# A change to a kernel

A Trainium2 kernel in raw Bass. Each change is traced through the code before it is run; then its result is given, and at the end why.

## The inputs

From the reference program:

~~~python
D_MODEL = 1024
BATCH = 1
SEQ = 256
DEPTH = 1
N_HEADS_DIL = 6
N_HEADS_MOBA = 6
N_HEADS_MEM = 4
N_HEADS_MIX = N_HEADS_DIL + N_HEADS_MOBA + N_HEADS_MEM
HEAD_DIM = D_MODEL // N_HEADS_MIX
W_DIL = N_HEADS_DIL * HEAD_DIM
W_MOBA = N_HEADS_MOBA * HEAD_DIM
W_MEM = N_HEADS_MEM * HEAD_DIM
MIX_WIDTH = W_DIL + W_MOBA + W_MEM
IN_WIDTH = 3 * W_DIL + 3 * W_MOBA + W_MEM
DIL_CONFIGS = ((128, 1), (512, 4), (2048, 16))
BAND_BLOCK = 128
MOBA_BLOCK = 256
MOBA_TOPK = 3
MOBA_QBLOCK = 128
MEM_LEN = 256
PEER_HEADS = 8
PEER_NKEYS = 128
PEER_EXPERTS = PEER_NKEYS * PEER_NKEYS
PEER_TOPK = 16
PEER_DKEY = 256
PEER_CHUNK = 128
RMS_EPS = 1e-6
NEG_INF = -1e30
DEPTH_2 = 2
CHUNK = 64
Q_BLOCK = 128
EPS = 1e-6
HEAD_DIM_2 = 64
FOX_HEADS = 8
FOX_W = FOX_HEADS * HEAD_DIM_2
SB_HEADS = 8
SB_W = SB_HEADS * HEAD_DIM_2
MLA_HEADS = 8
MLA_Q_RANK = 384
MLA_KV_RANK = 256
MLA_NOPE = 64
MLA_ROPE = 32
MLA_V = 64
MLA_W = MLA_HEADS * MLA_V
ROPE_BASE = 10000.0
N_BRANCH = 3
def setup_inputs(seed=0):
    out = dict(first_inputs(seed))
    for name, value in second_inputs(seed + 1).items():
        if name != "x":
            out[name + "_2"] = value
    return out
def setup_inputs(seed=0):
    import zlib
    import numpy as np
    out = dict(_drawn_inputs(seed))
    spreads = {}
    factors = {'qg_dil': 4.753,
     'kg_dil': 4.646,
     'qg_moba': 3.911,
     'kg_moba': 4.167,
     'qg_mem': 4.331,
     'kg_mem': 3.908,
     'g_memtok': 3.229,
     'og_dil': 3.725,
     'og_moba': 3.534,
     'og_mem': 4.26,
     'g_ffn': 2.944,
     'g_mix_2': 2.832,
     'b_ada_2': 5.403,
     'g_mla_q_2': 8.0,
     'w_mla_uq_2': 2.874,
     'g_mla_kv_2': 8.0}
    for name, (base, spread) in spreads.items():
        noise = np.random.default_rng([zlib.crc32(name.encode()), seed]).standard_normal(out[name].shape)
        drawn = base * np.exp(spread * noise) if base else spread * noise
        out[name] = jnp.asarray(drawn.astype(out[name].dtype))
    for name, factor in factors.items():
        out[name] = (out[name] * factor).astype(out[name].dtype)
    return out
~~~

## The kernel

This version passes the check below. Parts that the changes do not touch are left out, as marked.

~~~python
import math
from contextlib import ExitStack
import numpy as np
import concourse.bass as bass
from concourse import mybir
F32 = mybir.dt.float32
F32R = mybir.dt.float32r
U32 = mybir.dt.uint32
I32 = mybir.dt.int32
ALU = mybir.AluOpType
ACT = mybir.ActivationFunctionType
AX_X = mybir.AxisListType.X
P = 128
D = 1024
DC = D // P
S = 256
HD = 64
EPS = 1e-6
NEG = -1e30
SCALE = 1.0 / math.sqrt(HD)
MLA_SCALE = 96 ** -0.5
NLAYER = 2
FT = 22
NKEY = 128
LOWEST = -3.0e38
RING = 6
W_IN_QK, W_IN_V, MEM_K, MEM_V, W_OUT1, PEER_Q = 14, 8, 2, 2, 8, 16
ADA = 48
PEER_SLOTS = 2 * NKEY
# ... lines 30 to 38 stand in the diff
PEER_HALVES = 2 * PEER_SLOTS
L_QL, L_KVL, L_F, L_KR, L_FQK, L_FV, L_SQK, L_SV, L_UQ, L_UK, L_UV, L_GATE, L_WO, L_OUT, L_FFN, L_SLOTS = (
    int(x) for x in np.cumsum([0, 3, 2, 1, 2, 8, 4, 8, 4, 4, 2, 2, 24, 12, 8, 3 * FT]))
R_F, R_FQK, R_FV, R_KR, R_QL, R_KVL, R_SQK = (int(x) for x in np.cumsum([0, 1, 8, 4, 2, 3, 2]))
LAYER_ROWS = [r + j for r, n in ((R_QL, 3), (R_KVL, 2), (R_F, 1), (R_KR, 2), (R_FQK, 8), (R_FV, 4),
# ... lines 44 to 51 stand in the diff
def slot_of_half(h):
    return h // 2 if h < LH_GATE else L_GATE + (h - LH_GATE) // 2
def half_width(h):
    return 32 if h // 2 == L_F else 512
LT_QL, LT_KVL, LT_F, LT_KR, LT_FQK, LT_FV, LT_SQK, LT_SV, LT_UQ, LT_UK, LT_UV, LT_GATE, L_TILES = (
    int(x) for x in np.cumsum([0, 3, 2, 1, 2, 8, 2, 8, 2, 8, 4, 2, 24]))
assert L_TILES % 2 == 0
N_X, N_MEM, N_GROUP, N_PEER, N_LAYER, L_NORMS = 0, 1, 2, 5, 6, 1
W_MIX, W_FFN, L_WIDE = 0, 1, 2
HEADS1, HEADS2, SBH = 16, 16, 8
FOX, BREAK, LATENT = range(3)
UNITS = [(r // 2, 2 * k + r % 2) for k in range(4) for r in range(6)]
# ... lines 64 to 71 left out
C_ONES, C_BONES, C_IDENT, C_TRI, C_CAUS, C_CHNK, C_SB01, C_SBNEG, C_IOTA, C_IOTA16, C_INV, C_KEEP = (
    int(x) for x in np.cumsum([0, 128, 128, 128, 128, 384, 384, 384, 384, 128, 16, 2]))
E_DIST, E_LOGM, E_COLS = 0, 384, 768
def shape_constants():
# ... lines 76 to 82 left out
    def rows(f):
# ... lines 84 to 114 left out
SLOPES = [2.0 ** (-8.0 * n / 12) for n in range(1, 13)]
DIL_SLOPES, MOBA_SLOPES = SLOPES[0::2], SLOPES[1::2]
V_GMIX, V_GMEM, V_GQK, V_OG, V_GFFN, V_C, V_GFIN, V_B2, V_LAYER = (
# ... lines 118 to 120 left out
VN = V_LAYER + NLAYER * VL_COLS
def build(nc, stream, consts, early, vecs, x_in, mem_in, keys_in, pos_in, cond_in, sel_in, ada_in, out):
    with ExitStack() as ctx:
        def sb(name, shape, dt=F32):
            return ctx.enter_context(nc.sbuf_tensor(name, shape, dt))
        def sem(name):
            return ctx.enter_context(nc.semaphore(name))
        ring = sb("ring", [P, RING, 1024])
        xT = sb("xT", [P, DC, S])
        uT_at = nc.sbuf_base
        uT = sb("uT", [P, DC, S])
        cst = sb("cst", [P, C_KEEP])
        vec = sb("vec", [P, VN])
# ... lines 134 to 136 left out
        cosT = sb("cosT", [P, S])
        sinT = sb("sinT", [P, S])
# ... lines 139 to 142 left out
        part_hi = sb("part_hi", [P, 4, 512], F32R)
        lo_at = nc.sbuf_base
        part_lo = sb("part_lo", [P, 4, 512], F32R)
        w_hi = sb("w_hi", [P, 2, S], F32R)
        w_lo = sb("w_lo", [P, 2, S], F32R)
        roots = sb("roots", [P, 2, 512])
        root, rstd = roots[:, 0, :], roots[:, 1, :]
# ... lines 150 to 153 left out
        arena = sb("arena", [P, NKEY * S])
# ... lines 155 to 172 left out
        erl = cut(E_COLS)
        memT = cut(DC, S)
        bias = cut(12, 384)
        qk = cut(16, S)
        pairsq = cut(8, 512)
        v_dil = cut(2, 384)
        v_moba = cut(2, 384)
        v_mem = cut(2, 256)
# ... lines 181 to 207 left out
        G = arena[:, :].rearrange("p (i t) -> p i t", i=NKEY)
# ... lines 209 to 237 left out
        merged = uq
# ... lines 239 to 243 left out
        assert cut.at <= NKEY * S - 8 * P
        y_hi = nc.alloc_sbuf_tensor_at("y_hi", [P, 12, S], F32R, offset=arena_at + 4 * y_at)
        y_lo = nc.alloc_sbuf_tensor_at("y_lo", [P, 12, S], F32R, offset=arena_at + 4 * kr_at)
        m_hi = nc.alloc_sbuf_tensor_at("m_hi", [P, DC, S], F32R, offset=arena_at + 4 * fqk_at)
        m_lo = nc.alloc_sbuf_tensor_at("m_lo", [P, DC, S], F32R, offset=arena_at + 4 * sqk_at)
        sq_latent = sc_sb[:, 0:2, :].rearrange("p a b -> p (a b)").rearrange("p (a b) -> p a b", b=S)
        sq_kv = sc_sb[:, 2:3, :].rearrange("p a b -> p (a b)").rearrange("p (a b) -> p a b", b=S)
        tab = oT[:, 0:5, :]
# ... lines 252 to 257 stand in the diff
        TRI = cst[:, C_TRI:C_TRI + P]
        loaded = [sem(f"slot{i}_loaded") for i in range(RING)]
        slot_begun = sem("slot_begun")
# ... lines 261 to 267 left out
        u_ready = sem("normed_ready")
        psq_ready = sem("pair_squares_ready")
        psum_ready = sem("pair_sums_ready")
        proot_ready = sem("pair_roots_ready")
        pnorm_ready = sem("pair_normed")
        tile_full = sem("tile_full")
        tile_out = sem("tile_evicted")
# ... lines 275 to 297 left out
        half_begun = sem("half_slot_begun")
        hi_ready = sem("high_parts_ready")
        lo_ready = sem("low_parts_ready")
# ... lines 301 to 305 left out
        mod_ready = sem("mod_ready")
        acc_zero = sem("acc_zero")
        a_full = sem("expert_act_full")
# ... lines 309 to 315 stand in the diff
        cum_ready = sem("cum_ready")
        cq_ready = sem("latents_normed")
        rot_ready = sem("rotated_ready")
        gate_ready = sem("gates_ready")
        x_chunk = sem("residual_chunk_ready")
# ... lines 321 to 329 left out
        mhi_chunk = sem("merged_high_chunk_ready")
        mlo_chunk = sem("merged_low_chunk_ready")
# ... lines 332 to 339 left out
        merged_ready = sem("merged_ready")
# ... lines 341 to 354 left out
        def _(sp):
            sp.dma_start(xT[:, :, :], x_in).then_inc(in_loaded, 16)
            sp.dma_start(cst[:, :], consts).then_inc(in_loaded, 16)
            sp.dma_start(vec[:, :], vecs).then_inc(in_loaded, 16)
            sp.dma_start(memT, mem_in).then_inc(in_loaded, 16)
            sp.dma_start(erl, early).then_inc(in_loaded, 16)
            sp.dma_start(cond[:, :], cond_in).then_inc(in_loaded, 16)
            sp.dma_start(pos_i[:, :], pos_in).then_inc(in_loaded, 16)
# ... lines 363 to 369 stand in the diff
            sp.wait_ge(mix_taken, M_OUT1)
            sp.dma_start(keysT, keys_in).then_inc(keys_loaded, 16)
            def refill(it, s, row):
                sp.wait_ge(slot_begun, it * RING + (s + 2 - RING))
                sp.dma_start(ring[:, s, :], stream[row]).then_inc(loaded[s], 16)
# ... lines 375 to 398 left out
            with sp.Fori(0, NLAYER) as l:
                for n in range(L_SLOTS):
                    sp.wait_ge(slot_begun, l * L_SLOTS + (S_LAYER + n + 2 - RING))
                    sp.dma_start(ring[:, n % RING, :], stream[l * L_SLOTS + (S_LAYER + LAYER_ROWS[n])])\
                        .then_inc(loaded[n % RING], 16)
            for half in range(2):
                sp.wait_ge(fin_ready, half * 4 + 4)
                sp.dma_start(out[:, half * 4:half * 4 + 4, :], uT[:, half * 4:half * 4 + 4, :]).then_inc(stored, 16)
            sp.wait_ge(stored, 32)
        @block.tensor
        def _(pe):
            def slot(n, uses=0):
                pe.wait_ge(loaded[n % RING], (uses + (n // RING + 1)) * 16)
                return ring[:, n % RING, :]
            def free_bank(t, more=0):
                if not isinstance(more, int) or t >= 2:
                    pe.wait_ge(tile_out, more + (t - 1))
                return bank[t % 2]
            def linear(n, t, src, kc, uses=0, more=0, width=P):
                w = slot(n, uses)
                b = free_bank(t, more)
                for c in range(kc):
                    m = pe.matmul(b[0:width, 0:S], w[:, c * width:(c + 1) * width], src[:, c, :],
                                  start=c == 0, stop=c == kc - 1)
                    if c == 0:
                        m.then_inc(slot_begun, 1)
                m.then_inc(tile_full, 1)
                return m
            def tokens_major(n, t, src, kc, per, width, uses=0, more=0):
                for c in range(kc):
                    if c % per == 0:
                        w = slot(n + c // per, uses)
                    if c == 0:
                        pe.wait_ge(tile_out, more + t) if (t or not isinstance(more, int)) else None
                    for tt in range(2):
                        m = pe.matmul(bank[(t + tt) % 2][:, 0:width], src[:, c, tt * P:(tt + 1) * P],
                                      w[:, (c % per) * width:(c % per + 1) * width],
                                      start=c == 0, stop=c == kc - 1)
                        if c % per == 0 and tt == 0:
                            m.then_inc(slot_begun, 1)
                m.then_inc(tile_full, 2)
# ... lines 440 to 486 left out
                    if 0 <= a - 3:
                        values(a - 3)
            pe.wait_ge(in_loaded, 112)
# ... lines 490 to 508 stand in the diff
                qt, kt, _, _, _, h = heads1[a]
                p0 = (h % 2) * HD
                return [(lambda q: qk[p0:p0 + HD, qt, q * P:(q + 1) * P], qk[p0:p0 + HD, kt, :])]
            attention([(h[3], h[4], h[5]) for h in heads1], 0, 0, kind1)
            for g, chunks in enumerate((3, 3, 2)):
                square_sum(N_GROUP + g, chunks)
            pe.wait_ge(og_ready, 1)
            def mix(n, j, src, kc, c0=0, uses=0, more=0, base=0):
# ... lines 517 to 519 left out
                for c in range(kc):
                    m = pe.matmul(bank[4 + j % 2][:, 0:S], w[:, (c0 + c) * P:(c0 + c + 1) * P], src[:, c, :],
                                  start=c == 0, stop=c == kc - 1)
                    if c == 0 and c0 == 0:
                        m.then_inc(slot_begun, 1)
# ... lines 525 to 528 left out
            pe.wait_ge(u_ready, 3)
# ... lines 530 to 532 left out
            pe.wait_ge(tile_out, T_KEYS)
# ... lines 534 to 546 left out
            def passes(h, before, outs, u, l, fresh=None, width=P, **flags):
                pe.wait_ge(lo_ready, before + (h + 1))
                for c in range(4):
                    cc = (h % 2) * 4 + c
                    hi = part_hi[:, h % 4, c * width:(c + 1) * width]
                    lo = part_lo[:, h % 4, c * width:(c + 1) * width]
                    o, first, last = outs(cc)
                    if fresh is not None:
                        pe.wait_ge(fresh[0], fresh[1] + (cc + 1))
                    m = pe.matmul(o, hi, u(cc), start=first, stop=False, **flags)
                    if c == 0 and h % 2 == 0:
                        m.then_inc(slot_begun, 1)
                    m = pe.matmul(o, hi, l(cc), start=False, stop=False, **flags)
                    if c == 0:
                        m.then_inc(half_begun, 1)
                    m = pe.matmul(o, lo, u(cc), start=False, stop=last, **flags)
                return m
            def expert_act(i, k, turns, slots=12):
                more = turns * 6
                if not isinstance(more, int) or i >= 2:
                    pe.wait_ge(gelu_done, more + i)
                for h in (2 * k, 2 * k + 1):
                    m = passes(h, turns * (2 * slots), lambda c: (bank[i % 2][:, 0:S], c == 0, c == DC - 1),
# ... lines 570 to 579 stand in the diff
            for i in range(6):
                expert_act(i, i, 0)
            with pe.Fori(1, AHEAD // 6 - 1) as it:
                for r in range(6):
# ... lines 584 to 607 left out
            with pe.Fori(0, AHEAD // 12) as it:
# ... lines 609 to 612 left out
            with pe.Fori(0, (NKEY - AHEAD - 2) // 6) as it:
                for r in range(1, 7):
                    expert_act(AHEAD + r, 2 * AHEAD + 2 * r - 1, it)
                    expert_sum(AHEAD + r - 1, 2 * AHEAD + 2 * r, it)
            i, k = NKEY - 1, 2 * (NKEY - AHEAD - 1)
# ... lines 618 to 623 stand in the diff
                def square_chunk(c, w):
                    pe.wait_ge(sq_chunk, wide + (w * DC + c + 1))
                    m = pe.matmul(bank[2][:, 0:S], ONES, sq[:, c, :], start=c == 0, stop=c == DC - 1)
                    if c == DC - 1:
                        m.then_inc(wide_sum, 1)
                def project(n, t, fresh=None, width=P):
                    b = free_bank(T_LAYER + t, tiles)
                    for h in (2 * n, 2 * n + 1):
                        m = passes(h, before, lambda c: (b[0:width, 0:S], c == 0, c == DC - 1),
                                   lambda c: u_hi[:, c, :], lambda c: u_lo[:, c, :], fresh, width)
                    m.then_inc(tile_full, 1)
                def project_tokens(n, t):
                    pe.wait_ge(tile_out, tiles + (T_LAYER + t))
                    for c in range(DC):
                        h = 2 * n + c
                        pe.wait_ge(lo_ready, before + (h + 1))
                        hi, lo = part_hi[:, h % 4, :], part_lo[:, h % 4, :]
                        for tt in range(2):
                            o, rows = bank[(t + tt) % 2][:, :], slice(tt * P, (tt + 1) * P)
                            m = pe.matmul(o, u_hi[:, c, rows], hi, start=c == 0, stop=False)
                            if tt == 0 and h % 2 == 0:
                                m.then_inc(slot_begun, 1)
                            m = pe.matmul(o, u_lo[:, c, rows], hi, start=False, stop=False)
                            if tt == 0:
                                m.then_inc(half_begun, 1)
# ... lines 649 to 673 left out
                for j in range(8):
                    w = slot(S_LAYER + L_UQ + j // 2, uses)
                    b = free_bank(T_LAYER + LT_UQ + j, tiles)
                    for c in range(3):
                        m = pe.matmul(b[:, 0:S], w[:, ((j % 2) * 3 + c) * P:((j % 2) * 3 + c + 1) * P], qlT[:, c, :],
                                      start=c == 0, stop=c == 2)
                        if c == 0 and j % 2 == 0:
                            m.then_inc(slot_begun, 1)
                    m.then_inc(tile_full, 1)
                for j in range(4):
                    w = slot(S_LAYER + L_UK + j // 2, uses)
                    b = free_bank(T_LAYER + LT_UK + j, tiles)
                    for c in range(2):
                        m = pe.matmul(b[:, 0:S], w[:, ((j % 2) * 2 + c) * P:((j % 2) * 2 + c + 1) * P], kvlT[:, c, :],
                                      start=c == 0, stop=c == 1)
                        if c == 0 and j % 2 == 0:
                            m.then_inc(slot_begun, 1)
# ... lines 691 to 702 left out
                def unit_scores(u):
                    br, h = UNITS[u]
# ... lines 705 to 712 left out
                    for qt, keys, col in ((0, P, 0), (1, S, P)):
                        rows = slice(qt * P, (qt + 1) * P)
# ... lines 715 to 746 left out
                def unit_values(u):
                    br, h = UNITS[u]
# ... lines 749 to 824 left out
            for c in range(DC):
                pe.wait_ge(sq_chunk, NLAYER * L_WIDE * DC + c + 1)
# ... lines 827 to 829 left out
        def _(act):
            def evict(t, dst, more=0, func=ACT.Copy, scale=1.0, bias=0.0, width=S, rows=P, cols=None):
                act.wait_ge(tile_full, more + (t + 1))
                src = bank[t % 2][0:rows, 0:width]
                return act.activation(dst, src, func, scale=scale, bias=bias).then_inc(tile_out, 1)
            def take_root(k, width, more=0):
                act.wait_ge(sum_ready, more + (k + 1))
                act.activation(root[:, 0:S], bank[2][:, 0:S], ACT.Sqrt, scale=1.0 / width,
                               bias=small[:, 0:1]).then_inc(root_ready, 1)
            def attention(fulls, n0, more=0):
                def exps(a):
# ... lines 841 to 844 left out
                    for qt in range(2):
                        lo, hi = (0, w) if qt == 0 else (w, w + 256)
                        m = act.activation(pr_sb[:, a % 3, lo:hi], sc_sb[:, a % 3, lo:hi], ACT.Exp,
                                           bias=small[:, 8 + 2 * (a % 3) + qt:9 + 2 * (a % 3) + qt],
                                           accum_out=small[:, 16 + 2 * (a % 3) + qt:17 + 2 * (a % 3) + qt])
                    m.then_inc(exp_done, 1)
                def copy(a):
# ... lines 852 to 855 left out
                    act.activation(pt_sb[:, a % 2, 0:w], bank[4 + a % 2][:, 0:w], ACT.Copy).then_inc(pt_copied, 1)
# ... lines 857 to 865 left out
            def fetch_early(b):
                if b:
                    act.wait_ge(ada_early_used, 8 * b)
                for k in range(8):
                    act.dma_start(ada_early[:, k, :], ada_in[8 * b + k]).then_inc(ada_early_loaded[k], 16)
# ... lines 871 to 895 stand in the diff
            take_root(N_PEER, D)
            fetch_early(2)
            for j in range(PEER_Q):
                evict(T_PQ + j, qry[:, j, :])
            for j in range(8):
                evict(T_KEYS + j, simi[:, j // 4, (j % 4) * 4:(j % 4) * 4 + 4, :].rearrange("p a b -> p (a b)"),
                      width=512)
# ... lines 903 to 908 left out
            def split_half(n, h, uses, before, width=512):
                act.wait_ge(loaded[n % RING], (uses + (n // RING + 1)) * 16)
                if h >= 4 or not isinstance(before, int):
                    act.wait_ge(half_begun, before + (h - 2))
                act.activation(part_hi[:, h % 4, 0:width], ring[:, n % RING, (h % 2) * width:(h % 2 + 1) * width],
                               ACT.Copy).then_inc(hi_ready, 1)
# ... lines 915 to 926 left out
            for i in range(AHEAD - 6, AHEAD):
# ... lines 928 to 933 left out
                if i == AHEAD - 1:
                    act.wait_ge(turn_full, 1)
                    act.activation(pickT[:, 0:2, :].rearrange("p a b -> p (a b)"), bank[2][:, :], ACT.Copy)
                    act.activation(pickT[:, 2, :], bank[3][:, 0:S], ACT.Copy).then_inc(turn_out, 1)
                gelu(i, 0, G[:, i, :])
            act.drain().then_inc(pg_out, 4)
            with act.Fori(0, S // 16) as it:
                for q in range(4):
                    act.wait_ge(pg_scaled, it * 4 + (q + 1))
                    act.activation(G[:, AHEAD:NKEY, bass.ds(it * 16 + q * 4, 4)],
                                   bank[q][:, :].rearrange("p (t i) -> p i t", t=4)[:, AHEAD:NKEY, :],
                                   ACT.Copy).then_inc(pg_out, 1)
# ... lines 946 to 960 left out
            turns = (NLAYER * ADA - ADA_EARLY) // 6
            with act.Fori(0, turns) as it:
# ... lines 963 to 966 left out
                    high_parts(k0 + 2 * r + 5, it)
            with act.Fori(turns, (NKEY - AHEAD - 2) // 6) as it:
                for r in range(6):
# ... lines 970 to 975 stand in the diff
            def square_root(dst, src, scale):
                return act.activation(dst, src, ACT.Sqrt, scale=scale, bias=small[:, 0:1])
            def take_wide_root(w):
                act.wait_ge(wide_sum, w)
                square_root(root[:, 0:S], bank[2][:, 0:S], 1.0).then_inc(wide_root, 1)
            def high_chunk(c, at, shift):
                act.wait_ge(u_chunk, at + (c + 1))
                act.activation(u_hi[:, c, :], uT[:, c, :], ACT.Identity, bias=shift).then_inc(uhi_chunk, 1)
            with act.Fori(0, NLAYER) as l:
# ... lines 985 to 987 left out
                uses, wide = l * (L_SLOTS // RING), l * (L_WIDE * DC)
                def weight_high(h):
                    split_half(S_LAYER + slot_of_half(h), h, uses, l * L_HALVES + PEER_HALVES, half_width(h))
# ... lines 991 to 1019 left out
                for k in range(1, L_UQ + 1):
# ... lines 1021 to 1025 left out
                    if k == L_FQK:
                        act.wait_ge(latent_sum, l + 1)
                        square_root(root[:, 0:S], bank[2][:, 0:S], 1.0 / 384)
                        square_root(root[:, S:2 * S], bank[2][:, S:2 * S], 1.0 / 256).then_inc(latent_root, 1)
                        act.preload_act_table_set("natural_log_exp_and_others")
                    if k == L_FQK + 4:
# ... lines 1032 to 1035 left out
                        act.activation(fb[0:8, 3, :], fb[0:8, 2, :], ACT.Ln, bias=1.0).then_inc(f_ready, 1)
# ... lines 1037 to 1041 left out
                def unit_exps(u):
                    if UNITS[u][0] == BREAK:
# ... lines 1044 to 1048 left out
                        act.activation(e, e, ACT.Ln, bias=1.0).then_inc(ln_ready, 1)
# ... lines 1050 to 1053 left out
                    for qt, lo, hi in ((0, 0, P), (1, P, 384)):
                        k = 2 * (a % 3) + qt
                        m = act.activation(pr_sb[:, a % 3, lo:hi], sc_sb[:, a % 3, lo:hi], ACT.Exp,
                                           bias=small[:, 8 + k:9 + k], accum_out=small[:, 16 + k:17 + k])
                    m.then_inc(exp_done, 1)
                def unit_copy(u):
# ... lines 1060 to 1064 left out
                    act.activation(pt_sb[:, a % 2, 0:384], bank[4 + u % 2][:, 0:384], ACT.Copy).then_inc(pt_copied, 1)
# ... lines 1066 to 1075 left out
                for s in range(NUNIT + 3):
# ... lines 1077 to 1084 left out
                    if s + 1 < NUNIT:
                        weight_high(LH_GATE + 2 * s + 3)
                    if 0 <= s - 2 < NUNIT:
                        unit_copy(s - 2)
                weight_high(LH_WO + 1)
                weight_high(LH_WO + 2)
                act.drain()
                for br in range(3):
                    g = gates[:, 8 * br:8 * br + 8, :].rearrange("p a b -> p (a b)")
                    act.activation(g, g, ACT.Sigmoid).then_inc(gate_ready, 1)
# ... lines 1095 to 1110 stand in the diff
                        square_chunk(j - 1, wide + DC)
                    if j < 7:
                        weight_high(LH_OUT + 2 * j + 3)
                weight_high(LH_FFN + 1)
                square_chunk(DC - 1, wide + DC)
                take_wide_root(l * L_WIDE + 2)
                act.preload_act_table(ACT.Silu)
                weight_high(LH_FFN + 2)
                for c in range(DC):
                    high_chunk(c, wide + DC, vec[:, 24 + c:25 + c])
# ... lines 1121 to 1144 left out
        def _(pool):
            def low_half(n, h, before):
                pool.wait_ge(hi_ready, before + (h + 1))
                pool.tensor_tensor(part_lo[:, h % 4, :], ring[:, n % RING, (h % 2) * 512:(h % 2 + 1) * 512],
                                   part_hi[:, h % 4, :], ALU.subtract).then_inc(lo_ready, 1)
# ... lines 1150 to 1164 left out
        def _(v):
# ... lines 1166 to 1181 left out
            def attention(heads, n0, pair0, mask, dst, more=0, pmore=0):
                def top(a):
# ... lines 1184 to 1194 left out
                    else:
                        for qt in range(2):
                            lo, hi = (0, w) if qt == 0 else (w, w + 256)
# ... lines 1198 to 1203 left out
                def normalise(a):
# ... lines 1205 to 1209 left out
                    for qt in range(2):
                        lo, hi = (0, w) if qt == 0 else (w, w + 256)
# ... lines 1212 to 1224 left out
            v.memset(small[:, :], EPS)
            v.drain().then_inc(bias_ready, 1)
            v.wait_ge(in_loaded, 112)
# ... lines 1228 to 1238 stand in the diff
                v.wait_ge(ada_early_loaded[n % 8], 16 * (n // 8 + 1))
                w = ada_early[:, n % 8, :]
                v.tensor_tensor_reduce(w, w, cond[:, :], 1.0, 0.0, ALU.mult, ALU.add,
                                       mod[:, 0, n:n + 1]).then_inc(ada_early_used, 1)
            ang, kf, t1 = tab[:, 2, :], tab[:, 3, :], tab[:, 4, :]
            v.tensor_copy(t1, pos_i[:, :])
            v.drain()
            v.tensor_scalar(ang, t1, cst[:, C_INV:C_INV + 1], None, ALU.mult)
            v.drain()
            MAGIC = 12582912.0
            for k in range(2):
# ... lines 1250 to 1260 left out
                v.scalar_tensor_tensor(r, kf, -(2 * math.pi - 6.28125 - 0.0019340515136718750), r, ALU.mult, ALU.add)
                v.drain()
                if k == 0:
                    v.tensor_scalar(r, r, math.pi / 2, None, ALU.add)
                    v.drain()
                v.tensor_scalar(r, r, 3.1415925, -3.1415925, ALU.min, ALU.max)
                v.drain()
                if k == 1:
                    v.tensor_scalar(r, r, cst[:, C_INV + 1:C_INV + 2], None, ALU.mult)
# ... lines 1270 to 1292 stand in the diff
            for g, n in enumerate((3, 3, 2)):
                part = oT[:, at:at + n, :]
                norm(N_GROUP + g, part, lambda c, at=at: vec[:, V_OG + at + c:V_OG + at + c + 1], part, n)
# ... lines 1296 to 1298 left out
            def add_mix(j, more, gate):
# ... lines 1300 to 1304 left out
                return v.scalar_tensor_tensor(xT[:, jj, :], bank[4 + j % 2][:, 0:S], gate(jj), xT[:, jj, :],
                                              ALU.mult, ALU.add).then_inc(mix_taken, 1)
# ... lines 1307 to 1317 left out
            v.wait_ge(tile_full, T_KEYS)
            v.tensor_tensor(u_lo[:, :, :], uT[:, :, :], u_hi[:, :, :], ALU.subtract).then_inc(usplit_ready, 1)
# ... lines 1320 to 1335 left out
            for tt in range(2):
                v.wait_ge(tile_out, T_KEYS + 4 * (tt + 1))
# ... lines 1338 to 1340 left out
                v.wait_ge(tile_out, T_KEYS + 8)
# ... lines 1342 to 1389 left out
            def scale_grid(q, it):
                v.wait_ge(pg_full, it * 4 + (q + 3))
                part = G[:, 0:AHEAD, bass.ds(it * 16 + q * 4, 4)]
# ... lines 1393 to 1408 left out
            def rest_of_slot(n, k, before):
                for h in (2 * k, 2 * k + 1):
                    v.wait_ge(hi_ready, before + (h + 1))
                    v.tensor_tensor(part_lo[:, h % 4, :], ring[:, n % RING, (h % 2) * 512:(h % 2 + 1) * 512],
                                    part_hi[:, h % 4, :], ALU.subtract).then_inc(lo_ready, 1)
            def low_parts(k, turns):
                rest_of_slot(S_PEER + k, k, turns * 24)
            def split_weights(src, i):
                v.tensor_copy(w_hi[:, i % 2, :], src)
                v.drain()
                v.tensor_tensor(w_lo[:, i % 2, :], src, w_hi[:, i % 2, :], ALU.subtract).then_inc(w_ready, 1)
            def weigh(i, more, gi):
                v.wait_ge(gelu_done, more + (i + 2))
                v.wait_ge(y_step, more + (i - 1))
# ... lines 1423 to 1425 left out
            def weigh_ahead(i, it):
                if i >= 2 or not isinstance(it, int):
                    v.wait_ge(y_step, it * 12 + (i - 1))
# ... lines 1429 to 1452 left out
            turns = (NLAYER * ADA - ADA_EARLY) // 6
# ... lines 1454 to 1465 left out
            for l in range(NLAYER):
                vl = V_LAYER + l * VL_COLS
                v.tensor_tensor(mod[:, l, :], mod[:, l, :], vec[:, vl + VL_BADA:vl + VL_BADA + ADA], ALU.add)
                v.drain()
                for k, (col, gv) in enumerate(((8, VL_GMIX), (32, VL_GFFN))):
# ... lines 1471 to 1479 stand in the diff
                v.drain()
                for c in range(DC + 1):
                    if c < DC:
                        v.scalar_tensor_tensor(uT[:, c, :], xT[:, c, :], gain(c), rstd[:, 0:S], ALU.mult, ALU.mult)\
                            .then_inc(u_chunk, 1)
                    if c:
                        v.wait_ge(uhi_chunk, at + c)
                        v.scalar_tensor_tensor(u_lo[:, c - 1, :], uT[:, c - 1, :], shift(c - 1), u_hi[:, c - 1, :],
                                               ALU.add, ALU.subtract).then_inc(ulo_chunk, 1)
            with v.Fori(0, NLAYER) as l:
# ... lines 1490 to 1495 left out
                gm = small[:, 40:56]
# ... lines 1497 to 1503 left out
                before, wide = l * L_HALVES + PEER_HALVES, l * (L_WIDE * DC)
                def weight_low(h):
                    v.wait_ge(hi_ready, before + (h + 1))
                    w = half_width(h)
                    v.tensor_tensor(part_lo[:, h % 4, 0:w], ring[:, slot_of_half(h) % RING, (h % 2) * w:(h % 2 + 1) * w],
                                    part_hi[:, h % 4, 0:w], ALU.subtract).then_inc(lo_ready, 1)
# ... lines 1510 to 1513 left out
                for k in range(1, L_UQ):
# ... lines 1515 to 1517 left out
                    if k == L_F + 1:
                        v.wait_ge(tile_out, l * L_TILES + T_LAYER + LT_KVL + 2)
# ... lines 1520 to 1532 left out
                    if k == L_FQK + 3:
                        v.wait_ge(rope_ready, 1)
                        v.wait_ge(tile_out, l * L_TILES + T_LAYER + LT_KR + 2)
# ... lines 1536 to 1556 left out
                def unit_top(u):
                    v.wait_ge(score_full, unit0 + (HEADS1 + u + 1))
                    br, h = UNITS[u]
# ... lines 1560 to 1603 left out
                def unit_exponent(u):
# ... lines 1605 to 1609 left out
                    v.tensor_tensor(z, z, bank[4 + u % 2][:, 0:384], ALU.subtract).then_inc(ex_ready, 1)
                def take_pair(u):
                    br, h = UNITS[u]
# ... lines 1613 to 1620 left out
                    v.tensor_tensor(y_lo[:, at, :], o, y_hi[:, at, :], ALU.subtract).then_inc(out_taken, 1)
                weight_low(LH_GATE)
                weight_low(LH_GATE + 1)
                for s in range(NUNIT + 5):
# ... lines 1625 to 1631 left out
                    if s < NUNIT:
                        weight_low(LH_GATE + 2 * s + 2)
                    if 0 <= s - 1 < NUNIT:
                        unit_mid(s - 1)
# ... lines 1636 to 1649 stand in the diff
                    dst = merged[:, j, :] if br == 0 else prod[:, 0, :]
                    v.tensor_tensor(dst, bank[4 + jj % 2][:, 0:S], gates[:, jj, :], ALU.mult).then_inc(mix_taken, 1)
                    if br:
                        v.drain()
                        m = v.tensor_tensor(merged[:, j, :], merged[:, j, :], prod[:, 0, :], ALU.add)
# ... lines 1655 to 1663 stand in the diff
                                           ALU.mult, ALU.add).then_inc(mix_taken, 1)
                    v.drain().then_inc(x_chunk, 1)
                for j in range(8):
                    weight_low(LH_OUT + 2 * j + 2)
                    if j:
                        add_out(j - 1)
# ... lines 1670 to 1679 stand in the diff
                    if f >= 2:
                        v.wait_ge(d_step, more + (f - 1))
                    v.tensor_tensor(wgt2[:, f % 2, :], bank[1 + 2 * (f % 2)][:, 0:S], act2[:, f % 2, :], ALU.mult)
                    v.drain()
                    v.tensor_copy(w_hi[:, f % 2, :], wgt2[:, f % 2, :])
                    v.drain()
                    v.tensor_tensor(w_lo[:, f % 2, :], wgt2[:, f % 2, :], w_hi[:, f % 2, :], ALU.subtract)\
# ... lines 1687 to 1699 left out
                for c in range(DC):
                    v.scalar_tensor_tensor(xT[:, c, :], bank[4 + c // 2][:, (c % 2) * S:(c % 2 + 1) * S],
                                           vec[:, 40 + c:41 + c], xT[:, c, :], ALU.mult, ALU.add).then_inc(x_chunk, 1)
                v.drain()
            v.wait_ge(wide_root, NLAYER * L_WIDE + 1)
# ... lines 1705 to 1830 left out
~~~

## The check

Each version is built for the chip and then run in the instruction-level simulator with its race detector on. The run must end, and the outputs must be finite and agree with the reference within bounds. A version can fail by a data race, a semaphore race, a deadlock, NaN or inf, wrong values, a read of memory that it has not written, or a refusal by the build. The simulator fills memory that was never written with NaN and refuses most reads of bytes that still belong to an earlier tile. The race detector takes semaphore waits and drains, with what follows from them, as order. Queue order serves between TensorE's matmuls and transposes, except in the row-tile case below; on another engine it does not order a compute instruction's write after an earlier compute instruction's read, whatever the distance. It also counts as data races, when nothing orders them, two engines on one PSUM bank and 32-partition quadrant, reads included; two matmuls from different row tiles of one tiling mode into one bank and quadrant; and two Pool instructions in which different Q7 cores both read or both write the same 16 partitions, the cores being counted from each operand's start partition. A wait on an engine's compute instruction covers its earlier compute instructions. Most reads of SBUF or PSUM bytes last written under another tensor's name are refused, padding included.

## Change 1, to the kernel above

~~~diff
--- before.py
+++ after.py
@@ -30,9 +30,10 @@
 ADA_EARLY = 24
 AHEAD = 48
 S_QK = 0
-S_V = S_QK + W_IN_QK
-S_MEM = S_V + W_IN_V
-S_OUT1 = S_MEM + MEM_K + MEM_V
+S_MEM = S_QK + W_IN_QK
+S_V = S_MEM + MEM_K
+S_MEM_V = S_V + W_IN_V
+S_OUT1 = S_MEM_V + MEM_V
 S_PQ = S_OUT1 + W_OUT1
 S_PEER = S_PQ + PEER_Q
 S_LAYER = S_PEER + PEER_SLOTS
@@ -44,8 +45,8 @@
                                  (R_SQK, L_SLOTS - R_SQK)) for j in range(n)]
 NSLOT = S_LAYER + NLAYER * L_SLOTS
 assert S_LAYER % RING == 0 and L_SLOTS % RING == 0
-T_QK, T_V, T_MEM, T_PQ, T_KEYS, T_LAYER = (
-    int(x) for x in np.cumsum([0, W_IN_QK, 4, 4, PEER_Q, 8]))
+T_QK, T_MEM, T_V, T_MEM_V, T_PQ, T_KEYS, T_LAYER = (
+    int(x) for x in np.cumsum([0, W_IN_QK, 2, 4, 2, PEER_Q, 8]))
 LH_IN, LH_GATE, LH_WO, LH_OUT, LH_FFN, L_HALVES = (
     int(x) for x in np.cumsum([0, 2 * L_UQ, 48, 24, 16, 6 * FT]))
 assert all(h % 4 == 0 for h in (PEER_HALVES, LH_GATE, LH_WO, LH_OUT, LH_FFN, L_HALVES))
@@ -252,6 +253,9 @@
         sp_sb = arena[:, fb_at:fb_at + 3 * 384].rearrange("p (a b) -> p a b", a=3)
         pos_i = sb("pos_i", [P, S], I32)
         bank = [ctx.enter_context(nc.psum_tensor(f"bank{i}", [P, 512], F32)) for i in range(8)]
+        y_tok = arena[:, 0:4 * 512].rearrange("p (a b) -> p a b", a=4)
+        def turned_bank(c):
+            return bank[(0, 1, 3, 4)[c // 2]][:, (c % 2) * S:(c % 2 + 1) * S]
         ONES = cst[:, C_ONES:C_ONES + P]
         BONES = cst[:, C_BONES:C_BONES + P]
         IDENT = cst[:, C_IDENT:C_IDENT + P]
@@ -309,7 +313,9 @@
         gelu_done = sem("gelu_done")
         w_ready = sem("expert_weight_ready")
         y_step = sem("expert_sum_step")
-        y_taken = sem("sums_taken")
+        y_copied_act = sem("first_tokens_sums_copied")
+        y_copied_dve = sem("last_tokens_sums_copied")
+        y_turned = sem("sums_turned")
         turn_ready = sem("angles_ready")
         rope_ready = sem("rope_tables_ready")
         f_ready = sem("forget_logs_ready")
@@ -363,7 +369,11 @@
             for s in range(RING):
                 sp.dma_start(ring[:, s, :], stream[s]).then_inc(loaded[s], 16)
             nfirst = (S_PEER // RING) - 1
-            with sp.Fori(1, 1 + nfirst) as it:
+            for n in range(RING, 4 * RING):
+                sp.wait_ge(slot_begun, n + 2 - RING)
+                row = n + W_IN_V if S_MEM <= n < S_V else n - MEM_K if S_V <= n < S_MEM_V else n
+                sp.dma_start(ring[:, n % RING, :], stream[row]).then_inc(loaded[n % RING], 16)
+            with sp.Fori(4, 1 + nfirst) as it:
                 for s in range(RING):
                     sp.wait_ge(slot_begun, it * RING + (s + 2 - RING))
                     sp.dma_start(ring[:, s, :], stream[it * RING + s]).then_inc(loaded[s], 16)
@@ -490,19 +500,23 @@
             square_sum(N_X, DC)
             square_sum(N_MEM, DC)
             pe.wait_ge(u_ready, 1)
-            for j in range(W_IN_QK):
-                linear(S_QK + j, T_QK + j, uT, DC)
-            tokens_major(S_V, T_V, uT, DC, 2, 384)
-            tokens_major(S_V + 4, T_V + 2, uT, DC, 2, 384)
-            pe.wait_ge(u_ready, 2)
-            for j in range(2):
-                linear(S_MEM + j, T_MEM + j, memT, DC)
-            tokens_major(S_MEM + 2, T_MEM + 2, memT, DC, 4, 256)
-            for p in range(8):
+            def pair_sum(p):
                 pe.wait_ge(psq_ready, p + 1)
                 if p >= 2:
                     pe.wait_ge(proot_ready, p - 1)
                 pe.matmul(bank[2 + p % 2][:, :], BONES, pairsq[:, p, :], start=True, stop=True).then_inc(psum_ready, 1)
+            for j in range(W_IN_QK):
+                linear(S_QK + j, T_QK + j, uT, DC)
+                if j >= 3 and j % 2:
+                    pair_sum((j - 3) // 2)
+            pe.wait_ge(u_ready, 2)
+            for j in range(2):
+                linear(S_MEM + j, T_MEM + j, memT, DC)
+            pair_sum(6)
+            tokens_major(S_V, T_V, uT, DC, 2, 384)
+            pair_sum(7)
+            tokens_major(S_V + 4, T_V + 2, uT, DC, 2, 384)
+            tokens_major(S_MEM_V, T_MEM_V, memT, DC, 4, 256)
             pe.wait_ge(pnorm_ready, 8)
             pe.wait_ge(tile_out, T_PQ)
             def kind1(a):
@@ -570,10 +584,21 @@
                                lambda c: u_hi[:, c, :], lambda c: u_lo[:, c, :])
                 m.then_inc(a_full, 1)
             def expert_sum(i, k, turns, experts=6, slots=12):
+                def onto(o, w, part):
+                    return pe.matmul(o, w, part, start=False, stop=False, skip_group_check=True)
                 pe.wait_ge(w_ready, turns * experts + (i + 1))
                 for h in (2 * k, 2 * k + 1):
-                    m = passes(h, turns * (2 * slots), lambda c: (bank[4 + c // 2][:, (c % 2) * S:(c % 2 + 1) * S], False, False),
-                               lambda c: w_hi[:, i % 2, :], lambda c: w_lo[:, i % 2, :], skip_group_check=True)
+                    pe.wait_ge(lo_ready, turns * (2 * slots) + (h + 1))
+                    hi, lo = part_hi[:, h % 4, :], part_lo[:, h % 4, :]
+                    for tt in range(2):
+                        o, rows = bank[4 + 2 * tt + h % 2][:, :], slice(tt * P, (tt + 1) * P)
+                        m = onto(o, w_hi[:, i % 2, rows], hi)
+                        if tt == 0 and h % 2 == 0:
+                            m.then_inc(slot_begun, 1)
+                        m = onto(o, w_lo[:, i % 2, rows], hi)
+                        if tt == 0:
+                            m.then_inc(half_begun, 1)
+                        m = onto(o, w_hi[:, i % 2, rows], lo)
                 m.then_inc(y_step, 1)
             pe.wait_ge(tile_out, T_LAYER)
             pe.wait_ge(usplit_ready, 1)
@@ -618,6 +643,14 @@
             expert_act(i, 2 * AHEAD + k - 1, 0)
             expert_sum(i - 1, 2 * AHEAD + k, 0)
             expert_sum(i, 2 * AHEAD + k + 1, 0)
+            for c in range(DC):
+                if c % 4 == 0:
+                    pe.wait_ge(y_copied_act, c // 4 + 1)
+                    pe.wait_ge(y_copied_dve, c // 4 + 1)
+                for tt in range(2):
+                    m = pe.transpose(turned_bank(c)[:, tt * P:(tt + 1) * P],
+                                     y_tok[:, 2 * tt + c // 4, (c % 4) * P:(c % 4 + 1) * P], IDENT)
+                m.then_inc(y_turned, 1)
             with pe.Fori(0, NLAYER) as l:
                 uses, tiles = l * (L_SLOTS // RING), l * L_TILES
                 before, wide = l * L_HALVES + PEER_HALVES, l * (L_WIDE * DC)
@@ -871,25 +904,30 @@
             act.wait_ge(u_ready, 1)
             take_root(N_MEM, D)
             fetch_early(0)
-            for j in range(W_IN_QK):
-                evict(T_QK + j, qk[:, j, :])
-            for k, v in enumerate((v_dil, v_moba)):
-                for tt in range(2):
-                    evict(T_V + 2 * k + tt, v[:, tt, :], width=384)
-            for j in range(2):
-                evict(T_MEM + j, qk[:, 14 + j, :])
-            for tt in range(2):
-                evict(T_MEM + 2 + tt, v_mem[:, tt, :], width=256)
-            fetch_early(1)
-            act.wait_ge(turn_ready, 1)
-            act.activation(cosT[:, :], tab[:, 0, :], ACT.Sin)
-            act.activation(sinT[:, :], tab[:, 1, :], ACT.Sin).then_inc(rope_ready, 1)
-            for p in range(8):
+            def pair_root(p):
                 act.wait_ge(psum_ready, p + 1)
                 if p >= 1:
                     act.wait_ge(pnorm_ready, p)
                 act.activation(root[:, :], bank[2 + p % 2][:, :], ACT.Sqrt, scale=1.0 / HD,
                                bias=small[:, 0:1]).then_inc(proot_ready, 1)
+            for j in range(W_IN_QK):
+                evict(T_QK + j, qk[:, j, :])
+                if j >= 3 and j % 2:
+                    pair_root((j - 3) // 2)
+            for j in range(2):
+                evict(T_MEM + j, qk[:, 14 + j, :])
+            pair_root(6)
+            for tt in range(2):
+                evict(T_V + tt, v_dil[:, tt, :], width=384)
+            pair_root(7)
+            for tt in range(2):
+                evict(T_V + 2 + tt, v_moba[:, tt, :], width=384)
+            for tt in range(2):
+                evict(T_MEM_V + tt, v_mem[:, tt, :], width=256)
+            fetch_early(1)
+            act.wait_ge(turn_ready, 1)
+            act.activation(cosT[:, :], tab[:, 0, :], ACT.Sin)
+            act.activation(sinT[:, :], tab[:, 1, :], ACT.Sin).then_inc(rope_ready, 1)
             attention([h[3] for h in heads1], 0)
             for g, w in enumerate((384, 384, 256)):
                 take_root(N_GROUP + g, w)
@@ -970,6 +1008,9 @@
                     high_parts(k0 + 2 * r + 4, it)
                     gelu(AHEAD + 2 + r, it * 6)
                     high_parts(k0 + 2 * r + 5, it)
+            act.wait_ge(y_step, NKEY)
+            for k in range(2):
+                act.activation(y_tok[:, k, :], bank[4 + k][:, :], ACT.Copy).then_inc(y_copied_act, 1)
             def square_chunk(c, at):
                 act.wait_ge(x_chunk, at + (c + 1))
                 act.activation(sq[:, c, :], xT[:, c, :], ACT.Square, scale=D ** -0.5).then_inc(sq_chunk, 1)
@@ -1095,16 +1136,17 @@
                     for h in (2 * br + 3, 2 * br + 4):
                         weight_high(LH_WO + h)
                 act.preload_act_table(ACT.Sqrt)
+                def merged_high(c):
+                    act.wait_ge(merged_ready, l * DC + (c + 1))
+                    act.activation(m_hi[:, c, :], merged[:, c, :], ACT.Copy).then_inc(mhi_chunk, 1)
                 for h in range(9, 24):
                     weight_high(LH_WO + h)
-                    if h >= 18:
-                        c = h - 18
-                        act.wait_ge(merged_ready, l * DC + (c + 1))
-                        act.activation(m_hi[:, c, :], merged[:, c, :], ACT.Copy).then_inc(mhi_chunk, 1)
-                for c in (6, 7):
-                    weight_high(LH_OUT + c - 6)
-                    act.wait_ge(merged_ready, l * DC + (c + 1))
-                    act.activation(m_hi[:, c, :], merged[:, c, :], ACT.Copy).then_inc(mhi_chunk, 1)
+                    if h >= 19:
+                        merged_high(h - 19)
+                for c in (5, 6, 7):
+                    if c < 7:
+                        weight_high(LH_OUT + c - 5)
+                    merged_high(c)
                 for j in range(8):
                     weight_high(LH_OUT + 2 * j + 2)
                     if j:
@@ -1228,11 +1270,29 @@
             norm(N_X, xT[:, :, :], lambda c: vec[:, V_GMIX + c:V_GMIX + c + 1], uT, DC, 0, u_ready)
             v.drain()
             norm(N_MEM, memT, lambda c: vec[:, V_GMEM + c:V_GMEM + c + 1], memT, DC, 0, u_ready)
-            for h in range(6):
-                v.scalar_tensor_tensor(bias[:, h, :], erl[:, E_DIST:E_DIST + 384], DIL_SLOPES[h],
-                                       erl[:, E_LOGM:E_LOGM + 384], ALU.mult, ALU.add)
-                v.scalar_tensor_tensor(bias[:, 6 + h, :], erl[:, E_DIST:E_DIST + 384], MOBA_SLOPES[h],
-                                       cst[:, C_CAUS:C_CAUS + 384], ALU.mult, ALU.add)
+            for lo, n in ((0, 3), (6, 3), (12, 2)):
+                g = vec[:, V_GQK + lo:V_GQK + lo + n]
+                v.tensor_scalar(g, g, SCALE, None, ALU.mult)
+            for p in range(9):
+                if p < 8:
+                    v.wait_ge(tile_out, T_QK + 2 * p + 2)
+                    pair = qk[:, 2 * p:2 * p + 2, :].rearrange("p a b -> p (a b)")
+                    v.tensor_tensor(pairsq[:, p, :], pair, pair, ALU.mult).then_inc(psq_ready, 1)
+                if p < 6:
+                    v.scalar_tensor_tensor(bias[:, p, :], erl[:, E_DIST:E_DIST + 384], DIL_SLOPES[p],
+                                           erl[:, E_LOGM:E_LOGM + 384], ALU.mult, ALU.add)
+                    v.scalar_tensor_tensor(bias[:, 6 + p, :], erl[:, E_DIST:E_DIST + 384], MOBA_SLOPES[p],
+                                           cst[:, C_CAUS:C_CAUS + 384], ALU.mult, ALU.add)
+                if p >= 1:
+                    v.wait_ge(proot_ready, p)
+                    v.reciprocal(rstd[:, :], root[:, :]).then_inc(pnorm_ready, 1)
+                    v.drain()
+                    for j in range(2):
+                        t = 2 * (p - 1) + j
+                        v.scalar_tensor_tensor(qk[:, t, :], qk[:, t, :], vec[:, V_GQK + t:V_GQK + t + 1],
+                                               rstd[:, j * S:(j + 1) * S], ALU.mult, ALU.mult)
+                    v.drain()
+            v.drain().then_inc(pnorm_ready, 1)
             def modulation_early(n):
                 if n < 8:
                     v.wait_ge(cond_ready, 1)
@@ -1270,23 +1330,6 @@
             v.drain().then_inc(turn_ready, 1)
             for n in range(8):
                 modulation_early(n)
-            for lo, n in ((0, 3), (6, 3), (12, 2)):
-                g = vec[:, V_GQK + lo:V_GQK + lo + n]
-                v.tensor_scalar(g, g, SCALE, None, ALU.mult)
-            for p in range(8):
-                v.wait_ge(tile_out, 14 if p < 7 else T_MEM + 2)
-                pair = qk[:, 2 * p:2 * p + 2, :].rearrange("p a b -> p (a b)")
-                v.tensor_tensor(pairsq[:, p, :], pair, pair, ALU.mult).then_inc(psq_ready, 1)
-            for p in range(8):
-                v.wait_ge(proot_ready, p + 1)
-                v.reciprocal(rstd[:, :], root[:, :]).then_inc(pnorm_ready, 1)
-                v.drain()
-                for j in range(2):
-                    t = 2 * p + j
-                    m = v.scalar_tensor_tensor(qk[:, t, :], qk[:, t, :], vec[:, V_GQK + t:V_GQK + t + 1],
-                                               rstd[:, j * S:(j + 1) * S], ALU.mult, ALU.mult)
-                v.drain()
-            v.drain().then_inc(pnorm_ready, 1)
             attention([h[3] for h in heads1], 0, 0, lambda a: bias[:, heads1[a][2], :], lambda p: oT[:, p, :])
             v.drain()
             at = 0
@@ -1471,9 +1514,11 @@
                     v.scalar_tensor_tensor(gmod[:, l, 8 * k:8 * k + 8], mod[:, l, col:col + 8], 1.0,
                                            vec[:, vl + gv:vl + gv + 8], ALU.add, ALU.mult)
             v.wait_ge(y_step, NKEY)
+            for k in range(2):
+                v.tensor_copy(y_tok[:, 2 + k, :], bank[6 + k][:, :]).then_inc(y_copied_dve, 1)
             for c in range(DC):
-                v.tensor_tensor(xT[:, c, :], bank[4 + c // 2][:, (c % 2) * S:(c % 2 + 1) * S], xT[:, c, :],
-                                ALU.add).then_inc(x_chunk, 1)
+                v.wait_ge(y_turned, c + 1)
+                v.tensor_tensor(xT[:, c, :], turned_bank(c), xT[:, c, :], ALU.add).then_inc(x_chunk, 1)
             def normed_chunks(w, at, gain, shift):
                 v.wait_ge(wide_root, w)
                 v.reciprocal(rstd[:, 0:S], root[:, 0:S])
@@ -1636,14 +1681,16 @@
                     if s + 1 < NUNIT:
                         weight_low(LH_GATE + 2 * s + 3)
                 mixed = l * L_MIX
+                def merged_low(c):
+                    v.wait_ge(mhi_chunk, l * DC + (c + 1))
+                    v.tensor_tensor(m_lo[:, c, :], merged[:, c, :], m_hi[:, c, :], ALU.subtract)\
+                        .then_inc(mlo_chunk, 1)
                 weight_low(LH_WO + 1)
                 for jj in range(24):
                     br, j = jj // 8, jj % 8
                     weight_low(LH_WO + jj + 2)
-                    if br == 2 and j:
-                        v.wait_ge(mhi_chunk, l * DC + j)
-                        v.tensor_tensor(m_lo[:, j - 1, :], merged[:, j - 1, :], m_hi[:, j - 1, :], ALU.subtract)\
-                            .then_inc(mlo_chunk, 1)
+                    if br == 2 and j >= 2:
+                        merged_low(j - 2)
                     v.wait_ge(mix_full, mixed + (M_OUT1 + jj + 1))
                     if j == 0:
                         v.wait_ge(gate_ready, l * 3 + (br + 1))
@@ -1655,9 +1702,8 @@
                         if br == 2:
                             m.then_inc(merged_ready, 1)
                         v.drain()
-                v.wait_ge(mhi_chunk, l * DC + DC)
-                v.tensor_tensor(m_lo[:, DC - 1, :], merged[:, DC - 1, :], m_hi[:, DC - 1, :], ALU.subtract)\
-                    .then_inc(mlo_chunk, 1)
+                merged_low(DC - 2)
+                merged_low(DC - 1)
                 def add_out(j):
                     v.wait_ge(mix_full, mixed + (M_OUT1 + 24 + j + 1))
                     v.scalar_tensor_tensor(xT[:, j, :], bank[4 + j % 2][:, 0:S], vec[:, 16 + j:17 + j], xT[:, j, :],
@@ -1670,10 +1716,10 @@
                     if j < 7:
                         weight_low(LH_OUT + 2 * j + 3)
                 add_out(7)
-                for h in (1, 2):
+                weight_low(LH_FFN + 1)
+                normed_chunks(l * L_WIDE + 2, wide + DC, lambda c: gm[:, 8 + c:9 + c], lambda c: vec[:, 24 + c:25 + c])
+                for h in (2, 3):
                     weight_low(LH_FFN + h)
-                normed_chunks(l * L_WIDE + 2, wide + DC, lambda c: gm[:, 8 + c:9 + c], lambda c: vec[:, 24 + c:25 + c])
-                weight_low(LH_FFN + 3)
                 def hidden(f, more):
                     v.wait_ge(up_full, more + (f + 1))
                     v.wait_ge(silu_done, more + (f + 1))
~~~

### Trace

1. The hunks, in order.
 - Constants: `S_MEM` 14, `S_V` 16, `S_MEM_V` 24, `S_OUT1` 26; `T_MEM` 14, `T_V` 16, `T_MEM_V` 20, `T_PQ` 22.
 - New views `y_tok` (arena columns 0 to 2047) and `turned_bank` (banks 0, 1, 3, 4). Semaphores `y_copied_act`, `y_copied_dve` and `y_turned` replace `y_taken`.
 - SP: slots 6 to 23 become a static loop with row remapping.
 - PE: pair sums on banks 2 and 3 move among the projections.
 - PE: `expert_sum` becomes token-major on banks 4 to 7. Sixteen transposes follow the last sum.
 - ACT: roots and evictions are reordered. Two copies of banks 4 and 5 are added, and `merged_high` runs one step later.
 - DVE: squaring and pair norm move ahead of the rope angles, into one loop with the bias. Two copies of banks 6 and 7 are added, the residual add reads `turned_bank`, `merged_low` runs later, and the FFN halves are reordered.

2. Stream rows. Old rows: QK 0 to 13, V 14 to 21, memory K 22 and 23, memory V 24 and 25. Slots 14 and 15 take `n + W_IN_V` = 22 and 23. Slots 16 to 23 take `n - MEM_K` = 14 to 21. Slot 24 onward is unchanged. `S_PEER` is 50, so `nfirst` is 7 and `Fori(4, 8)` covers slots 24 to 47. The wait `n + 2 - RING` matches the loop form: n=6 gives 2 and n=23 gives 19. PE consumes the slots in that order, with one `slot_begun` each. Rows and counts agree.

3. Tile numbers. The sum 14+2+4+2 is 22, so `T_PQ`, `T_KEYS` 38 and `T_LAYER` 46 are unchanged. ACT evicts 0 to 13, 14 and 15, 16 and 17, 18 and 19, then 20 and 21, which is PE's order. `tokens_major` at 16 waits for `tile_out` 16, which tile 15's eviction supplies.

4. Can the interleaved pair pipeline lock?
 - First: `pair_sum(0)` follows linear 3 and needs `psq_ready` 1, given after `tile_out` 2. `pair_root(0)` follows eviction 3. DVE p=1 squares after `tile_out` 4, then waits `proot_ready` 1.
 - Middle, p=5: `pair_sum(5)` follows linear 13 and needs squares after `tile_out` 12. `pair_root(5)` needs `pnorm_ready` 5, given in DVE trip 5 after root 4.
 - Last: `pair_root(6)` sits between evictions 15 and 16 and needs `psq_ready` 7 (`tile_out` 14) and `pnorm_ready` 6. `pair_sum(7)` needs `tile_out` 16, and `pair_root(7)` follows eviction 17.
 Every wait points backwards, so there is no cycle.

5. Shared buffers there. Does the first pair root overwrite `root` while the memory norm reads it? `pair_root(0)` follows `psum_ready` 1, which follows `psq_ready` 1, a DVE instruction after that norm. The same chain, back through `proot_ready`, orders the write of `rstd`. The normalised write to `qk` follows the squares' read through `proot_ready` p. The drain after `reciprocal` covers both `rstd` and the scaled `vec`. Bank 2+p%2 is reused after `proot_ready` p-1, so the root of p-2 has finished reading it.

6. Rope tables. `tab` lies in `oT`. The removed DVE root waits used to follow ACT's Sin reads, so what now orders attention's `oT` writes after them? ACT issues both Sin activations before `attention`. A head's output needs `exp_done` and `pt_copied` from ACT, and a wait on those covers ACT's earlier compute instructions. `fetch_early(1)` waits for eight modulations, which DVE issues after the pair loop and without waiting on Sin, so it does not lock.

7. `expert_sum`. Stationary `w_hi[:, i % 2, rows]` is [experts, 128 tokens] and moving `part_hi` is [experts, 512]. Output goes to bank 4+2*tt+h%2, one full bank. Three products remain: hi·hi, lo·hi and hi·lo. Both operands are F32R, as in `project_tokens`. `slot_begun` rises once per slot and `half_begun` once per half. All four banks are still covered with `start=False`. The zeroing lines are left out, but the region is the same 4 × 512 columns. Shapes and counts hold.

8. `y_tok`. It is a view of `arena` covering G rows 0 to 7. Those are weighed before `w_ready`, hence before `y_step` reaches NKEY, for which both copying engines wait. ACT reads banks 4 and 5 and DVE reads 6 and 7, with no overlap. Indices 2*tt+half agree with `2 * tt + c // 4`. Where `sq` lies is left out, so nothing is concluded about it.

9. The transposes. PE waits at c=0 for both first copies and at c=4 for both second ones. Writing bank 4 at c=6 is therefore after ACT's copy of it. Banks 0 and 1 were last read by ACT's gelu, before its copies. FP32 in, FP32 PSUM out, with `IDENT` in SBUF: legal.

10. Can PE and DVE meet in one bank? `bank[(0, 1, 3, 4)[c // 2]][:, (c % 2) * S:...]` gives c=0 bank 0 columns 0 to 255, and c=1 bank 0 columns 256 to 511.
 - PE: after c=0's second transpose, `m.then_inc(y_turned, 1)`. At c=1, `c % 4` is nonzero, so PE waits for nothing and writes bank 0 over 128 partitions.
 - DVE: `v.wait_ge(y_turned, c + 1)` passes at 1, and the `tensor_tensor` reads bank 0 columns 0 to 255.
 Is there a backward wait? `x_chunk` goes to ACT's `square_chunk`, and PE's next `sq_chunk` wait is in the layer loop, after all sixteen transposes. The waits at c=4 name copies of ACT and DVE, and DVE made its copies before these adds. Nothing orders DVE's read for c=0 against PE's write for c=1.
 The Trainium skill's PSUM page says that a TensorE write and a VectorE read on one bank and quadrant collide even on disjoint columns. The same pairing occurs at c=2/3 in bank 1, c=4/5 in bank 3 and c=6/7 in bank 4.

11. Does the old form share this? The old add waited once for `y_step` NKEY, with PE finished in those banks. The hazard is new.

12. `merged` reorder. ACT at h=19 needs merged chunk 0 (jj=16), while DVE at jj=18 needs high half 20, then `mhi_chunk` 1. At jj=22 DVE needs OUT+0, issued after `merged_high(4)`, which needs jj=20. At jj=23 it needs OUT+1, after `merged_high(5)`, which needs jj=21. No cycle appears.

13. FFN halves. DVE takes `weight_low(LH_FFN + 1)`, then the norm, then halves 2 and 3. ACT gives the wide root before high half 2, and that half and the high chunks after it need no later low half, so the norm does not wait on DVE's later halves.

14. Weighing: the early reorder, the expert sum and the merge shift hold up. The fault is in the turning back, where DVE reads half a bank while PE may write the other half, on every such pair. No earlier failure was found in the printed lines, so the forecast is a race report on bank 0 at the first residual add after the experts.

Verdict before the run: it fails with a data race (chance of passing: 5 in 100).

### Result

The version failed with a data race.

~~~text
PsumBankConflict: PSUM bank conflict (core 0): DVE READ(bank0) and the earlier PE WRITE(bank0) both use PSUM bank 0, partitions 0-31, and nothing orders them: the earlier instruction is PE instruction #5434 and engine DVE is only synchronized with PE instructions through #5432.
Prior Instruction I-3649 :  PE Matmult out=[dt.float32@bank0_set+384:[[512, 128], [1, 128]]] in=[dt.float32@cst_set+256:[[2194, 128], [1, 128]], dt.float32@arena_set+1152:[[32768, 128], [1, 128]]] start_tensor_calc=True stop_tensor_calc=True is_transpose=True tile_size=(128, 128) tile_position=(0, 0)  update:S[sums_turned]++1
Current Instruction I-12028 : DVE TensorTensor wait:S[sums_turned]>=1 out=[dt.float32@xT_set:[[2048, 128], [1, 256]]] in=[dt.float32@bank0_set:[[512, 128], [1, 256]], dt.float32@xT_set:[[2048, 128], [1, 256]]] op=AluOpType.add  update:S[residual_chunk_ready]++1
~~~

## Trying a fix

Step 10 found this: the PE transpose #5434 writes `bank0_set+384`, chunk 1's second half, while DVE's add, released by `sums_turned` at 1, reads bank 0 and knows PE only through #5432. A repair must finish the transposes of a bank before its first add.

~~~diff
--- before.py
+++ after.py
@@ -1517,6 +1517,6 @@
             for k in range(2):
                 v.tensor_copy(y_tok[:, 2 + k, :], bank[6 + k][:, :]).then_inc(y_copied_dve, 1)
+            v.wait_ge(y_turned, DC)
             for c in range(DC):
-                v.wait_ge(y_turned, c + 1)
                 v.tensor_tensor(xT[:, c, :], turned_bank(c), xT[:, c, :], ALU.add).then_inc(x_chunk, 1)
             def normed_chunks(w, at, gain, shift):
~~~

PE raises `y_turned` exactly DC times and never waits for these adds before that, so the single wait is met and every transpose precedes every bank read. It also puts `x_chunk`, hence ACT's writes of `sq`, after PE's last read of `y_tok`, wherever `sq` lies. The remaining risk is a second fault in left-out lines or in the reordered merge and FFN halves, which the stopped run never reached. Chance of passing: 84 in 100.

The patched version passed the check.

The run confirms that `v.wait_ge(y_turned, DC)` leaves no reported fault; it was not run on a chip. It cures the fault with more order than this collision needs: for it, one wait for each pair of chunks that share a bank would do, and the overlap of adds with later transposes is given up. "A repair must finish the transposes of a bank before its first add" is too strict: separate banks for chunks that overlap would serve too. Whether `sq` shares bytes with `y_tok` stays open; if it does, those looser repairs would also have to keep ACT's writes of `sq` after PE's reads of `y_tok`.

## Why change 1 failed

The deciding rule is on the Trainium skill's PSUM page: a TensorE write and a VectorE read in one bank and quadrant collide even on disjoint columns. A chip can be harmed: where the two accesses overlap in time, the page gives `PSUM_COLLISION`, status 1004 and mostly wrong data for the colliding reader. Before the change, `v.wait_ge(y_step, NKEY)` stood before the residual add's reads, which were of banks 4 to 7.

The trace in hindsight. Step 10 decided it, and step 11 rightly found the hazard new. Recounted: slots 14 and 15 take rows 22 and 23, `T_LAYER` is 46, `nfirst` is 7, and the waits of steps 4 and 12 hold. The patched version keeps the reorderings of steps 2 to 7, 12 and 13, and its pass settles them together for the simulator, none of them tested alone. Steps 6, 8 and 9 rested partly on left-out lines: DVE's attention waits, the weighing of the G rows and gelu's reads. Step 9 did not say who last read bank 3.

To carry over. When results that a second engine consumes chunk by chunk share a PSUM bank and a 32-partition quadrant, check that the consumer waits for all of them before it reads one, or that the producer waits for the read of one chunk before it writes the next. Disjoint columns do not help in one bank and quadrant.
